# A change to a kernel

A Trainium2 kernel in raw Bass. Each change is traced through the code before it is run; then its result is given, and at the end why.

## The inputs

From the reference program:

~~~python
D_MODEL = 1024
BATCH = 1
SEQ = 512
DEPTH = 2
CHUNK = 64
N_META = 16
N_A_LAYERS = DEPTH // 2
N_B_LAYERS = DEPTH - N_A_LAYERS
S5_GROUP = 16
S5_GROUPS = D_MODEL // S5_GROUP
S5_STATE = 64
S5_MIN_STEP = 1e-3
S5_MAX_STEP = 1e-1
N_HEADS = 16
N_KV_HEADS = 4
HEAD_DIM = 64
GQ = N_HEADS // N_KV_HEADS
WINDOW = 128
WINDOW_CHUNKS = WINDOW // CHUNK
FFN_DIM = 2816
CONV_WIDTH = 3
RMS_EPS = 1e-6
NEG_INF = -1e30
kernel_name = 'yoco_s5_swa_sink_convffn_meta'
_drawn_inputs = setup_inputs
def setup_inputs(seed: int = 0) -> dict:
    key = jax.random.key(seed)
    ks = jax.random.split(key, 24)
    nrm = jax.random.normal
    f32 = jnp.float32
    D, F, G, P, Hc = D_MODEL, FFN_DIM, S5_GROUPS, S5_STATE, S5_GROUP
    qd, kvd = N_HEADS * HEAD_DIM, 2 * N_KV_HEADS * HEAD_DIM
    n_idx = jnp.arange(P, dtype=f32)
    return {
        'x': nrm(ks[0], (BATCH, SEQ, D), f32),
        'meta': nrm(ks[1], (N_META, D), f32),
        's5_norm': 1.0 + 0.02 * nrm(ks[2], (N_A_LAYERS, D), f32),
        's5_lambda_re': -0.5 + 0.01 * nrm(ks[3], (N_A_LAYERS, G, P), f32),
        's5_lambda_im': math.pi * n_idx + 0.01 * nrm(ks[4], (N_A_LAYERS, G, P), f32),
        's5_log_step': jax.random.uniform(ks[5], (N_A_LAYERS, G), f32, math.log(S5_MIN_STEP), math.log(S5_MAX_STEP)),
        's5_b_re': nrm(ks[6], (N_A_LAYERS, G, P, Hc), f32) * (2 * Hc) ** -0.5,
        's5_b_im': nrm(ks[7], (N_A_LAYERS, G, P, Hc), f32) * (2 * Hc) ** -0.5,
        's5_c_re': nrm(ks[8], (N_A_LAYERS, G, Hc, P), f32) * (2 * P) ** -0.5,
        's5_c_im': nrm(ks[9], (N_A_LAYERS, G, Hc, P), f32) * (2 * P) ** -0.5,
        's5_d': nrm(ks[10], (N_A_LAYERS, D), f32),
        's5_w_glu': nrm(ks[11], (N_A_LAYERS, D, 2 * D), f32) * D ** -0.5,
        'kv_norm': 1.0 + 0.02 * nrm(ks[12], (D,), f32),
        'w_kv': nrm(ks[13], (D, kvd), f32) * D ** -0.5,
        'attn_norm': 1.0 + 0.02 * nrm(ks[14], (N_B_LAYERS, D), f32),
        'w_q': nrm(ks[15], (N_B_LAYERS, D, qd), f32) * D ** -0.5,
        'sinks': 0.5 * nrm(ks[16], (N_B_LAYERS, N_HEADS), f32),
        'w_o': nrm(ks[17], (N_B_LAYERS, qd, D), f32) * qd ** -0.5,
        'ffn_norm': 1.0 + 0.02 * nrm(ks[18], (DEPTH, D), f32),
        'ffn_w_up': nrm(ks[19], (DEPTH, D, 2 * F), f32) * D ** -0.5,
        'ffn_conv': nrm(ks[20], (DEPTH, CONV_WIDTH, 2 * F), f32) * CONV_WIDTH ** -0.5,
        'ffn_w_down': nrm(ks[21], (DEPTH, F, D), f32) * F ** -0.5,
        'final_norm': 1.0 + 0.02 * nrm(ks[22], (D,), f32),
    }
def setup_inputs(seed=0):
    import zlib
    import numpy as np
    out = dict(_drawn_inputs(seed))
    spreads = {}
    factors = {'s5_norm': 5.671,
     's5_lambda_re': 8.0,
     's5_b_re': 2.898,
     's5_b_im': 2.92,
     's5_c_re': 2.888,
     's5_c_im': 2.876,
     'kv_norm': 8.0,
     'attn_norm': 8.0,
     'sinks': 4.288,
     'ffn_norm': 2.784,
     'final_norm': 2.825}
    for name, (base, spread) in spreads.items():
        noise = np.random.default_rng([zlib.crc32(name.encode()), seed]).standard_normal(out[name].shape)
        drawn = base * np.exp(spread * noise) if base else spread * noise
        out[name] = __import__('jax').numpy.asarray(drawn.astype(out[name].dtype))
    for name, factor in factors.items():
        out[name] = (out[name] * factor).astype(out[name].dtype)
    return out
~~~

## The kernel

This version passes the check below. Parts that the changes do not touch are left out, as marked.

~~~python
from contextlib import ExitStack
import numpy as np
import concourse.bass as bass
from concourse import mybir
F32 = mybir.dt.float32
F32R = mybir.dt.float32r
I32 = mybir.dt.int32
ACT = mybir.ActivationFunctionType
ALU = mybir.AluOpType
AX = mybir.AxisListType
P = 128
D = 1024
SEQ = 512
META = 16
L = SEQ + META
HALF = L // 2
KD = D // P
FFN = 2816
KF = FFN // P
EPS = 1e-6
G, S, HC = 64, 64, 16
# ... lines 22 to 27 stand in the diff
NQ = NCH + 1
BAND = 2 * CH
KEYS = BAND + META
HD = 64
HEADS = 16
# ... lines 33 to 48 left out
class Chain:
    def __init__(self, eng, sem):
        self.eng, self.sem, self.base, self.moving, self.k = eng, sem, 0, None, 0
    def did(self, ins):
        self.k += 1
        ins.then_inc(self.sem, 1)
        return self.value()
# ... lines 56 to 60 left out
    def sync(self):
        self.eng.wait_ge(self.sem, self.value())
    def link(self, ins):
        self.did(ins)
        self.sync()
# ... lines 66 to 71 left out
def trunk(nc, x, meta, s5_norm, s5_lambda_re, s5_lambda_im, s5_log_step, s5_b_re, s5_b_im, s5_c_re, s5_c_im,
# ... lines 73 to 78 left out
    def at(name, col, cols, dtype=F32):
        assert first + col + cols <= last, name
        return nc.alloc_sbuf_tensor_at(name, [P, cols], dtype, offset=4 * (first + col))
# ... lines 82 to 84 left out
        def put(self, name, cols, dtype=F32):
            assert self.col + cols <= self.end, (name, self.col + cols - self.end)
            t = at(name, self.col, cols, dtype)
            self.col += (cols + 7) // 8 * 8
            return t
    W_RAW, W_SPL = 2 * KS * P, 4 * KS * P
    Z_K = 0
    Z_H = Z_K + 616
    Z_RAW = Z_H + KD * L
    Z_SPL = Z_RAW + W_RAW
    Z_A = Z_SPL + W_SPL
    Z_B = Z_A + 2 * KD * L
    Z_C = Z_B + 2 * KF * L
    C_COLS = last - first - Z_C
    z = Zone(Z_K, Z_H - Z_K)
    ident = z.put("ident", P)
# ... lines 101 to 111 left out
    raw = at("raw", Z_RAW, W_RAW)[:].rearrange("p (b c) -> p b c", b=2)
    zs = Zone(Z_SPL, W_SPL)
    w_hi = zs.put("w_hi", W_SPL // 2, F32R)[:].rearrange("p (b c) -> p b c", b=2)
    w_lo = zs.put("w_lo", W_SPL // 2, F32R)[:].rearrange("p (b c) -> p b c", b=2)
    tiles = lambda t, n: t[:].rearrange("p (k n) -> p k n", k=n)
    za = Zone(Z_A, 2 * KD * L)
    xa_hi = tiles(za.put("xa_hi", KD * L, F32R), KD)
    xa_lo = tiles(za.put("xa_lo", KD * L, F32R), KD)
    zb = Zone(Z_B, 2 * KF * L)
    act_hi = tiles(zb.put("act_hi", KF * L, F32R), KF)
    act_lo = tiles(zb.put("act_lo", KF * L, F32R), KF)
    f32 = lambda ap: ap.bitcast(F32)
    def tile_of(t, m, a=0, b=L):
        return t[:, m, a:b] if isinstance(m, int) else t[:, bass.ds(m, 1), a:b].rearrange("p a n -> p (a n)")
    def column(t, m):
        return t[:, m:m + 1] if isinstance(m, int) else t[:, bass.ds(m, 1)]
# ... lines 128 to 134 stand in the diff
            for r in range(2)]
# ... lines 136 to 157 stand in the diff
    pi = zp.put("pm_int", P, I32)
    lst = zp.put("lst", 2)
    stp = zp.put("stp", 2)
    se = {n: zp.put("se_" + n, 2) for n in ("a", "b", "c", "d")}
    sei = zp.put("se_int", 2, I32)
    g5row = zp.put("g5row", TH)
# ... lines 164 to 167 left out
    win_t = zh.put("win_t", 2 * 2 * 4 * TH)[:].rearrange("p (b r q t h) -> p b r q t h", b=2, r=2, q=4, t=T)
    win = zh.put("win", 2 * 2 * 4 * P)[:].rearrange("p (b r q s) -> p b r q s", b=2, r=2, q=4)
    zr = Zone(Z_RAW, W_RAW)
    bbar = [zr.put(f"bbar{r}", PAIRS * HC)[:].rearrange("p (q h) -> p q h", q=PAIRS) for r in range(2)]
# ... lines 172 to 177 stand in the diff
    zs = Zone(Z_SPL, W_SPL)
    kern = zs.put("kern", 2 * 8 * TH)[:].rearrange("p (b q c) -> p b q c", b=2, q=8)
    zs = Zone(Z_SPL + 4 * TH * 7, W_SPL - 4 * TH * 7)
    bpad = [zs.put(f"bpad{r}", PAIRS * 2 * HC)[:].rearrange("p (q g h) -> p q g h", q=PAIRS, g=2) for r in range(2)]
    zc = Zone(Z_C, C_COLS)
    rinv = zc.put("rinv", L)
# ... lines 184 to 192 left out
    zc = Zone(Z_C + 3 * L + 2 * L, 2 * (L + 2) + 2 * L + L)
# ... lines 194 to 198 left out
    zb = Zone(Z_B, 2 * KF * L)
# ... lines 200 to 205 left out
    za = Zone(Z_A, 2 * KD * L)
# ... lines 207 to 213 left out
    za = Zone(Z_A, 2 * KD * L)
# ... lines 215 to 222 left out
    with ctx:
        sem = lambda name: ctx.enter_context(nc.semaphore(name))
# ... lines 225 to 227 left out
        raw_landed = [sem("raw_landed0"), sem("raw_landed1")]
        hi_done, lo_done, slab_used = sem("hi_done"), sem("lo_done"), sem("slab_used")
        act_chain, dve_chain, pool_chain = sem("act_chain"), sem("dve_chain"), sem("pool_chain")
        consts_set, x_in, par_in, rows_in, b_in, c_in, g5_in, d_in, xt_in = (
            sem(n) for n in ("consts_set", "x_in", "par_in", "rows_in", "b_in", "c_in", "g5_in", "d_in", "xt_in"))
        angles_ready, sincos_ready, par_ready, ssq5_ready, rst5_ready, xn_ready = (
            sem(n) for n in ("angles_ready", "sincos_ready", "par_ready", "ssq5_ready", "rst5_ready", "xn_ready"))
        s5_full = sem("s5_full")
# ... lines 236 to 242 stand in the diff
        glu_x_hi = sem("glu_x_hi")
        glu_sig, glu_mul, ubuf_zero = sem("glu_sig"), sem("glu_mul"), sem("ubuf_zero")
        RES = ("glu", "dn0", "o", "dn1")
        h_done, sq_done, acc_zero, acc_done, x_hi_done, x_lo_done = (
            {p: sem(f"{n}_{p}") for p in RES} for n in ("h_done", "sq_done", "acc_zero", "acc_done", "x_hi_done",
                                                        "x_lo_done"))
        stat_full, stat_read, rinv_ready = (
            {p: sem(f"{n}_{p}") for p in ("glu", "dn0", "o")} for n in ("stat_full", "stat_read", "rinv_ready"))
        UPS = ("up0", "up1")
        up_evicted, tap_done, conv_gate, silu_done, act_done, act_hi_done, act_lo_done = (
            {p: sem(f"{n}_{p}") for p in UPS} for n in ("up_evicted", "tap_done", "conv_gate", "silu_done", "act_done",
                                                        "act_hi_done", "act_lo_done"))
        dint_set, dist_abs, dist_set, pads_zero = (sem(n) for n in ("dint_set", "dist_abs", "dist_set", "pads_zero"))
        kv_evicted, v_full, v_copied, kv_written, k_in, v_in = (
            sem(n) for n in ("kv_evicted", "v_full", "v_copied", "kv_written", "k_in", "v_in"))
        xq_hi_done, xq_lo_done, q_evicted, scores_done, m_ready, exp_done, rden_ready, p_ready = (
            sem(n) for n in ("xq_hi_done", "xq_lo_done", "q_evicted", "scores_done", "m_ready", "exp_done",
                             "rden_ready", "p_ready"))
        pt_full, pt_copied, pv_done, ao_hi_done, ao_lo_done = (
            sem(n) for n in ("pt_full", "pt_copied", "pv_done", "ao_hi_done", "ao_lo_done"))
        hg_done, ot_full, ot_copied, fin_full, fin_rms, fin_rinv, scaled_act, scaled_dve, written = (
# ... lines 264 to 273 stand in the diff
        def full_wait(eng, name):
            eng.wait_ge(s5_full, fill_of[name] + 1)
        def copied_wait(eng, name):
            n = fill_of[name]
            eng.wait_ge(s5_free[n % 4], n // 4 + 1)
        def frees(ins, name):
            ins.then_inc(s5_free[fill_of[name] % 4], 1)
        @block.sync
        def _(sp):
            dma = sp.dma_start
            dma(pm["lr"][0:PAIRS, :], s5_lambda_re[0].rearrange("(q t) s -> q (t s)", t=2)).then_inc(par_in, 16)
            dma(pm["li"][0:PAIRS, :], s5_lambda_im[0].rearrange("(q t) s -> q (t s)", t=2)).then_inc(par_in, 16)
            dma(lst[0:PAIRS, :], s5_log_step[0].rearrange("(q t) -> q t", t=2)).then_inc(par_in, 16)
            dma(xc[0:2, :], meta.rearrange("(c t) d -> c (t d)", t=T)).then_inc(x_in, 16)
            dma(xc[2:NC, :], x[0].rearrange("(c t) d -> c (t d)", t=T)).then_inc(x_in, 16)
            for t in range(T):
                dma(g5row[0:G, t * HC:(t + 1) * HC], s5_norm[0].rearrange("(g h) -> g h", g=G)).then_inc(g5_in, 16)
            for n, g in enumerate((ffn_norm[0], kv_norm, attn_norm[0], ffn_norm[1], final_norm)):
                dma(grow[n * KD:(n + 1) * KD, :], g.rearrange("(k p) -> k p", p=P)).then_inc(rows_in, 16)
# ... lines 293 to 295 left out
            dma(sinkrow[:, :], sinks[0].partition_broadcast(P)).then_inc(rows_in, 16)
            for r, b in enumerate((s5_b_re, s5_b_im)):
                dma(braw[r], b[0].rearrange("(q t) s h -> (t s) q h", t=2)).then_inc(b_in, 16)
            for r, c in enumerate((s5_c_re, s5_c_im)):
                for t in range(2):
                    dma(craw[r][:, :, t, :],
                        c[0].rearrange("g h s -> (g h) s").rearrange("(r q) s -> q r s", r=KD)).then_inc(c_in, 16)
# ... lines 303 to 312 stand in the diff
                for t in range(T):
                    for g2 in range(2):
                        dma(toep[t * HC:(t + 1) * HC, 16 * b:16 * (b + 1), t * HC:TH].rearrange(
                                "p (q g) c -> p q g c", g=2)[:, :, g2],
                            kern[g2 * HC:(g2 + 1) * HC, b % 2, :, 0:TH - t * HC]).then_inc(toep_in[b], 16)
            def load(buf, src, nk, split):
                if split is not None:
# ... lines 320 to 327 stand in the diff
                with sp.Fori(start, turns) as i:
                    cols = [sp.snap(i * (2 * P) + c) for c in (0, other, P, other + P)]
                    split = [sp.snap(i * 4 + (base + n - 1)) for n in range(4)]
                    for n in range(4):
                        load(n % 2, w[:, :, bass.ds(cols[n], P)], KD, split[n])
            def down(w, base):
                with sp.Fori(0, KD) as i:
                    col = sp.snap(i * P)
# ... lines 336 to 408 left out
        def _(act):
            chain = Chain(act, act_chain)
            run = nc.scalar.activation
# ... lines 412 to 426 left out
            for t in range(T):
                if t >= 2:
                    chain.wait(chain.value() - 1)
# ... lines 430 to 432 left out
            run(ssq5[0:NC, :], ssq5[0:NC, :], ACT.Sqrt, scale=1.0 / D, bias=eps[0:NC, :]).then_inc(ssq5_ready, 1)
            act.wait_ge(rst5_ready, 1)
            for t in range(T):
                run(xn[0:NC, :, t, :], xc[0:NC, t * D:(t + 1) * D].rearrange("c (g h) -> c g h", g=G), ACT.Copy,
                    scale=rst5[0:NC, t:t + 1]).then_inc(xn_ready, 1)
            for r in range(2):
                name = f"c{r}"
                full_wait(act, name)
                for t in range(2):
                    part = slice(t * S, (t + 1) * S)
                    ins = run(cpow[r][part, :, 0, :].rearrange("p (b x) h -> p b x h", b=2),
# ... lines 444 to 474 stand in the diff
                    full_wait(act, f"t{k - 2}")
                for half in range(2):
                    ins = run(gy[0:NC, k % 2].rearrange("c t (b g h) -> c b g t h", b=2, h=HC)[:, half],
# ... lines 478 to 491 stand in the diff
                    act.wait_ge(acc_done[p], m - 1)
                run(sq[:, par, :], tile_of(h, m), ACT.Square).then_inc(sq_done[p], 1)
                if g is not None:
                    mi = m if isinstance(m, int) else act.snap(m)
                    run(tile_of(xa_hi, mi), tile_of(h, mi), ACT.Copy, scale=column(gain(g), mi)
                        ).then_inc(x_hi_done[p], 1)
            def rms(p):
                act.wait_ge(stat_full[p], 1)
                run(halves(rinv[:, :]), acc_of(3), ACT.Sqrt, scale=1.0 / D, bias=eps[:, :]).then_inc(stat_read[p], 1)
            def gate(m, par):
# ... lines 502 to 504 left out
                run(halves(sig[:, par, :]), acc_of(2 * par + 1), ACT.Sigmoid).then_inc(glu_sig, 1)
# ... lines 506 to 639 left out
            if runs("dn1"):
# ... lines 641 to 644 left out
                for n in (0, 2):
                    run(otok[:, n, :], otok[:, n, :], ACT.Copy, scale=rinv[:, n:n + 1]).then_inc(scaled_act, 1)
        @block.tensor
        def _(pe):
            mm, tr = nc.tensor.matmul, nc.tensor.transpose
            def begin(name):
                n = fill_of[name]
                if n >= 4:
                    pe.wait_ge(s5_free[n % 4], n // 4)
                return slot[n % 4]
            pe.wait_ge(consts_set, 1)
            pe.wait_ge(par_ready, 1)
            pe.wait_ge(g5_in, 16 * T)
            pe.wait_ge(rows_in, 16 * 7)
# ... lines 659 to 664 stand in the diff
                ins = tr(ps[:, 0, 232 + n * 4 * KF:232 + (n + 1) * 4 * KF], crow[0:4 * KF, n * P:(n + 1) * P],
                         ident[0:4 * KF, 0:4 * KF])
            ins.then_inc(s5_full, 1)
            pe.wait_ge(c_in, 64)
            for r in range(2):
                ps = begin(f"c{r}")
# ... lines 671 to 673 left out
                ins.then_inc(s5_full, 1)
            pe.wait_ge(xn_ready, T)
            for b in range(8):
                ps = begin(f"u{b}")
                for n in range(8):
                    ins = tr(ps[:, n // 4, (n % 4) * NC:(n % 4 + 1) * NC], xn[0:NC, 8 * b + n].rearrange("c t h -> c (t h)"),
# ... lines 680 to 685 stand in the diff
                    for q in range(4):
# ... lines 687 to 709 stand in the diff
                    q = 8 * b + n
                    for r in range(2):
# ... lines 712 to 725 stand in the diff
                ps = begin(f"y{k}")
                for n in range(8):
                    g, u = 8 * k + n, 2 * k + n // 4
                    if n % 4 == 0:
                        pe.wait_ge(zpad_ready, u + 1)
                    o = ps[0:NC, n // 4, (n % 4) * TH:(n % 4 + 1) * TH]
                    mm(o, u5[:, g, :], toep[:, g, :], start=True, stop=False)
                    for r in range(2):
                        ins = mm(o, zpad[:, u % 3, (n // 2) % 2, n % 2, r, :],
                                 cpow[r][:, g // 2, 1:T + 1, :].rearrange("p k h -> p (k h)"),
                                 start=False, stop=r == 1)
                    if n == 3:
                        ins.then_inc(zpad_used, 1)
                ins.then_inc(s5_full, 1)
            def operand(k):
                copied_wait(pe, f"y{k}")
                ps = begin(f"t{k}")
# ... lines 743 to 754 stand in the diff
                for k in range(nk):
                    if ready is not None:
                        ready(k)
                    for n, (w, xx) in enumerate(((w_hi, x_hi), (w_hi, x_lo), (w_lo, x_hi))):
                        for half, (a, b) in enumerate(((0, cut), (cut, L))):
                            ins = mm(slot[dst][:, half, 0:b - a], w[:, buf, k * P:(k + 1) * P], xx[:, k0 + k, a:b],
# ... lines 761 to 823 left out
            def attention():
# ... lines 825 to 852 left out
                def heads(j, hp, e, ahead):
# ... lines 854 to 868 left out
                    def product(t):
                        pe.wait_ge(pt_copied, hp * GRP + (t + 1))
                        for n in range(GRP):
                            blk = GRP * t + n
                            for half in range(2):
                                part = slice(half * HD, (half + 1) * HD)
# ... lines 875 to 950 left out
        def _(dve):
            chain = Chain(dve, dve_chain)
            tt, ts, stt = nc.vector.tensor_tensor, nc.vector.tensor_scalar, nc.vector.scalar_tensor_tensor
            copy = nc.vector.tensor_copy
# ... lines 955 to 972 left out
            def cmul(o, a, b, tmp):
                tt(o[0], a[0], b[0], ALU.mult)
                tt(tmp[0], a[1], b[1], ALU.mult)
                tt(o[1], a[0], b[1], ALU.mult)
                chain.did(tt(tmp[1], a[1], b[0], ALU.mult))
                chain.sync()
                tt(o[0], o[0], tmp[0], ALU.subtract)
                chain.did(tt(o[1], o[1], tmp[1], ALU.add))
                chain.sync()
# ... lines 982 to 1024 left out
            nc.vector.reciprocal(rst5[0:NC, :], ssq5[0:NC, :]).then_inc(rst5_ready, 1)
            full_wait(dve, "par")
            ps = fslot("par")
            for r in range(2):
                copy(lpow[r][:, 1, :], ps[:, 0, r * PAIRS:(r + 1) * PAIRS])
# ... lines 1030 to 1035 stand in the diff
                copy(sink[part, :], sinkrow[part, :].rearrange("p (a b) -> p a b", b=2)[:, :, half])
            last = copy(conv_w[:, :], ps[:, 0, 232:232 + 12 * KF])
# ... lines 1038 to 1055 stand in the diff
                    ins = copy(bpad[r][part, :, g2, :], bbar[r][part, :, :])
            ins.then_inc(bpad_ready, 1)
            def in_map(b):
                if b >= 2:
                    full_wait(dve, f"w{b - 2}")
# ... lines 1061 to 1067 stand in the diff
                tt(o[1], lp[0], bb[1], ALU.mult)
                link(tt(tmp[1], lp[1], bb[0], ALU.mult))
                tt(o[0], o[0], tmp[0], ALU.subtract)
                tt(o[1], o[1], tmp[1], ALU.add).then_inc(win_t_ready, 1)
                dve.wait_ge(win_t_ready, b + 1)
            dve.wait_ge(xn_ready, T)
            in_map(0)
            in_map(1)
            for b in range(8):
                full_wait(dve, f"u{b}")
                g8 = slice(8 * b, 8 * b + 8)
                frees(tt(u5[:, g8, :].rearrange("p (a g) c -> p a g c", a=2),
# ... lines 1080 to 1110 stand in the diff
                for half in range(2):
                    view = lambda t: t[:, k, :].rearrange("p (c b t) -> p b t c", b=2, t=T // 2)[:, half]
# ... lines 1113 to 1128 stand in the diff
                tt(hm, acc_of(e), hm, ALU.add).then_inc(h_done[p], 1)
                if g is not None:
                    dve.wait_ge(x_hi_done[p], m + 1)
                    stt(tile_of(xa_lo, m), tile_of(h, m), column(gain(g), m), f32(tile_of(xa_hi, m)),
                        ALU.mult, ALU.subtract).then_inc(x_lo_done[p], 1)
            def inverse_rms(p, scaled=False):
# ... lines 1135 to 1137 left out
                if scaled:
                    ts(rinv8[:, :], rinv[:, :], HD ** -0.5, None, ALU.mult).then_inc(rinv_ready[p], 1)
# ... lines 1140 to 1155 left out
            def up(p, l, before):
# ... lines 1157 to 1178 left out
                par = [0]
# ... lines 1180 to 1191 left out
            def attention():
# ... lines 1193 to 1203 left out
                def q_out(hp, e):
# ... lines 1205 to 1207 left out
                    for x in range(2):
                        part = slice(x * HD, (x + 1) * HD)
# ... lines 1210 to 1291 left out
        def _(pool):
            chain = Chain(pool, pool_chain)
            link = chain.link
            tt, ts, memset = nc.gpsimd.tensor_tensor, nc.gpsimd.tensor_scalar, nc.gpsimd.memset
# ... lines 1296 to 1301 left out
            pool.wait_ge(consts_set, 1)
            link(tt(diag2[0:2 * HC, :], ident[0:2 * HC, 0:HC], ident[0:2 * HC, HC:2 * HC], ALU.add))
            tt(dskip[0:2 * HC], drow[0:2 * HC], diag2[0:2 * HC, None, :].to_broadcast([2 * HC, PAIRS, HC]), ALU.mult
               ).then_inc(dskip_ready, 1)
# ... lines 1306 to 1318 stand in the diff
                link(tt(o[0], o[0], tmp, ALU.add))
# ... lines 1320 to 1335 stand in the diff
                   ).then_inc(lo_done, 1)
            def add_square(p, m, par):
                pool.wait_ge(sq_done[p], m + 1)
                if isinstance(m, int) and m == 0:
# ... lines 1340 to 1342 left out
                tt(acc[:, :], acc[:, :], sq[:, par, :], ALU.add).then_inc(acc_done[p], 1)
# ... lines 1344 to 1380 left out
            def down(p, base, nxt):
                def tile(m, e, last):
                    if is0(m):
                        pool.wait_ge(act_done[{"dn0": "up0", "dn1": "up1"}[p]], KF)
                        if p == "dn0":
                            pool.wait_ge(stat_full["glu"], 1)
                            d = dint[:, :].rearrange("p (n j) -> p n j", n=NQ)
                            for half in range(2):
                                part = slice(half * CH, (half + 1) * CH)
# ... lines 1390 to 1476 left out
~~~

## The check

Each version is built for the chip and then run in the instruction-level simulator with its race detector on. The run must end, and the outputs must be finite and agree with the reference within bounds. A version can fail by a data race, a semaphore race, a deadlock, NaN or inf, wrong values, a read of memory that it has not written, or a refusal by the build. The simulator fills memory that was never written with NaN and refuses most reads of bytes that still belong to an earlier tile.

## Change 1, to the kernel above

~~~diff
--- before.py
+++ after.py
@@ -22,6 +22,7 @@
 T = 8
 NC = L // T
 PAIRS = G // 2
+NV = NC - 1
 TH = T * HC
 CH = 64
 NCH = SEQ // CH
@@ -128,7 +129,6 @@
     za = Zone(Z_A, 2 * KD * L)
     xc = za.put("xc", T * D)
     za = Zone(Z_A, 2 * KD * L)
-    xt = za.put("xt", 5 * D)
     zb = Zone(Z_B, 2 * KF * L)
     u5 = zb.put("u5", G * NC)[:].rearrange("p (g c) -> p g c", g=G)
     cpow = [zb.put(f"cpow{r}", PAIRS * (T + 1) * HC)[:].rearrange("p (q k h) -> p q k h", q=PAIRS, k=T + 1)
@@ -136,22 +136,23 @@
     toep = zb.put("toep", G * TH)[:].rearrange("p (g c) -> p g c", g=G)
     xn = at("xn", Z_B + G * NC + 2 * PAIRS * (T + 1) * HC, G * TH)[:].rearrange(
         "p (g t h) -> p g t h", g=G, t=T)
-    dtmp = [zb.put(f"dtmp{n}", 512) for n in range(2)]
-    ptmp = zb.put("ptmp", 4 * (T + 1) * HC)
+    zpad = zb.put("zpad", 3 * 8 * NC)[:].rearrange("p (u q g r c) -> p u q g r c", u=3, q=2, g=2, r=2)
+    Z_ZPAD = zb.col - 3 * 8 * NC
+    ltmp = [at(f"ltmp{n}", Z_ZPAD + 512 * n, 512) for n in range(2)]
+    xt = at("xt", Z_B + G * NC + 2 * PAIRS * (T + 1) * HC, 4 * D)
+    xt_meta = at("xt_meta", Z_B + G * NC + PAIRS * (T + 1) * HC, D)
+    dtmp = [at(f"dtmp{n}", Z_A + 14 * L + 520 * n, 520) for n in range(2)]
     zc = Zone(Z_C, C_COLS)
-    zst = zc.put("zst", 2 * PAIRS * NC)[:].rearrange("p (q r c) -> p q r c", q=PAIRS, r=2)
+    phase = zc.put("phase", PAIRS * 2 * NV)[:].rearrange("p (q r c) -> p q r c", q=PAIRS, r=2)
+    zrot = zc.put("zrot", 2 * 8 * NV)[:].rearrange("p (b q r c) -> p b q r c", b=2, q=4, r=2)
     gy = zc.put("gy", 2 * T * P)[:].rearrange("p (b t c) -> p b t c", b=2, t=T)
     lpow = [zc.put(f"lpow{r}", PAIRS * (T + 1))[:].rearrange("p (k q) -> p k q", k=T + 1) for r in range(2)]
     coef = [zc.put(f"coef{r}", PAIRS) for r in range(2)]
-    l8a = zc.put("l8a", 2 * PAIRS)[:].rearrange("p (q r) -> p q r", r=2)
-    l8b = zc.put("l8b", 2 * PAIRS)[:].rearrange("p (q r) -> p q r", r=2)
-    st1 = zc.put("st1", 2 * PAIRS)[:].rearrange("p (q r) -> p q r", r=2)
-    st2 = zc.put("st2", 2 * PAIRS)[:].rearrange("p (q r) -> p q r", r=2)
+    rho = zc.put("rho", PAIRS)
+    ph = [zc.put(f"ph{n}", 2 * PAIRS)[:].rearrange("p (r q) -> p r q", r=2) for n in range(2)]
     gain5 = zc.put("gain5", G)
     ssq5 = zc.put("ssq5", T)
     rst5 = zc.put("rst5", T)
-    zpad = at("zpad", Z_B + G * NC + 2 * PAIRS * (T + 1) * HC + G * TH, 3 * 8 * NC)[:].rearrange(
-        "p (u q g r c) -> p u q g r c", u=3, q=2, g=2, r=2)
     zp = Zone(Z_C, 2 * PAIRS * NC)
     pm = {n: zp.put("pm_" + n, P) for n in ("lr", "li", "ar", "ai", "r", "th", "n", "s", "c", "a", "b", "d",
                                             "lbr", "lbi", "cr", "ci")}
@@ -172,6 +173,7 @@
     dskip = zr.put("dskip", PAIRS * HC)[:].rearrange("p (q h) -> p q h", q=PAIRS)
     drow = zr.put("drow", PAIRS * HC)[:].rearrange("p (q h) -> p q h", q=PAIRS)
     diag2 = zr.put("diag2", HC)
+    ptmp = zr.put("ptmp", 4 * T * HC)
     zs = Zone(Z_SPL, W_SPL)
     braw = [zs.put(f"braw{r}", PAIRS * HC)[:].rearrange("p (q h) -> p q h", q=PAIRS) for r in range(2)]
     craw = [zs.put(f"craw{r}", KD * 2 * S)[:].rearrange("p (r t s) -> p r t s", r=KD, t=2) for r in range(2)]
@@ -236,7 +238,7 @@
         s5_free = [sem(f"s5_free{n}") for n in range(4)]
         lpow_ready, cpow_ready, dskip_ready, toep_zero = (
             sem(n) for n in ("lpow_ready", "cpow_ready", "dskip_ready", "toep_zero"))
-        win_t_ready, scan_done, kern_d_ready = (sem(n) for n in ("win_t_ready", "scan_done", "kern_d_ready"))
+        win_t_ready, kern_d_ready = (sem(n) for n in ("win_t_ready", "kern_d_ready"))
         bpad_ready, zpad_zero, zpad_ready, zpad_used = (
             sem(n) for n in ("bpad_ready", "zpad_zero", "zpad_ready", "zpad_used"))
         toep_in = [sem(f"toep_in{b}") for b in range(4)]
@@ -264,10 +266,11 @@
             sem(n) for n in ("hg_done", "ot_full", "ot_copied", "fin_full", "fin_rms", "fin_rinv", "scaled_act",
                              "scaled_dve", "written"))
         block = ctx.enter_context(nc.Block())
-        fills = (["par", "c0", "c1"] + [f"u{b}" for b in range(8)]
-                 + [name for b in range(8) for name in (f"w{b}", f"v{b}")]
-                 + [f"g{b}" for b in range(4)] + [f"h{k}" for k in range(KD)]
-                 + ["y0"] + [name for k in range(1, KD) for name in (f"y{k}", f"t{k - 1}")] + [f"t{KD - 1}"])
+        fills = ["par", "c0", "c1"] + [f"u{b}" for b in range(8)]
+        for b in range(8):
+            fills += [f"w{b}", f"v{b}"] + [f"g{b // 2}"] * (b % 2 == 0)
+            fills += [f"y{b - 2}"] * (b >= 2) + [f"t{b - 3}"] * (b >= 3)
+        fills += ["y6", "t5", "y7", "t6", "h0", "h1", "h2", "h3", "t7", "h4", "h5", "h6", "h7"]
         fill_of = {name: n for n, name in enumerate(fills)}
         fslot = lambda name: slot[fill_of[name] % 4]
         N_FILLS = [len([n for n in range(len(fills)) if n % 4 == k]) for k in range(4)]
@@ -303,10 +306,6 @@
             for g2 in range(2):
                 dma(drow[g2 * HC:(g2 + 1) * HC], s5_d[0].rearrange("(q g h) -> g q h", g=2, h=HC)[g2].partition_broadcast(HC)
                     ).then_inc(d_in, 16)
-            full_wait(sp, "u7")
-            dma(xt[:, 0:4 * D].rearrange("p (n d) -> p n d", n=4), x[0].rearrange("(n p) d -> p n d", p=P)
-                ).then_inc(xt_in, 16)
-            dma(xt[0:META, 4 * D:5 * D], meta).then_inc(xt_in, 16)
             sp.wait_ge(toep_zero, 1)
             for b in range(4):
                 sp.wait_ge(kern_d_ready, b + 1)
@@ -320,8 +319,12 @@
                     sp.wait_ge(hi_done, split)
                     sp.wait_ge(lo_done, split)
                 dma(raw[:, buf, 0:nk * P].rearrange("p (k c) -> p k c", k=nk), src).then_inc(raw_landed[buf], 16)
+            sp.wait_ge(win_t_ready, 8)
             load(0, glu_v[:, :, 0:P], KD, None)
             load(1, glu_v[:, :, D:D + P], KD, None)
+            full_wait(sp, "y3")
+            dma(xt[:, :].rearrange("p (n d) -> p n d", n=4), x[0].rearrange("(n p) d -> p n d", p=P)).then_inc(xt_in, 16)
+            dma(xt_meta[0:META, :], meta).then_inc(xt_in, 16)
             load(0, glu_v[:, :, P:2 * P], KD, 1)
             load(1, glu_v[:, :, D + P:D + 2 * P], KD, 2)
             def two_streams(w, start, turns, other, base):
@@ -444,31 +447,18 @@
                               fslot(name)[part, :, :].rearrange("p b (x t h) -> p b x t h", t=2, h=HC)[:, :, :, t, :],
                               ACT.Copy, scale=(1.0, -1.0)[r])
                 frees(ins, name)
-            for b in range(8):
+            def input_map(b):
                 name = f"w{b}"
                 full_wait(act, name)
-                ins = run(win[:, b % 2].rearrange("p r q s -> p r (q s)"), fslot(name)[:, :, :], ACT.Copy)
-                frees(ins, name)
-            for b in range(4):
+                frees(run(win[:, b % 2].rearrange("p r q s -> p r (q s)"), fslot(name)[:, :, :], ACT.Copy), name)
+            def kernels(b):
                 name = f"g{b}"
                 full_wait(act, name)
                 if b >= 2:
                     act.wait_ge(toep_in[b - 2], 32 * T)
                 frees(run(kern[0:2 * HC, b % 2].rearrange("p (a q) c -> p a (q c)", a=2), fslot(name)[0:2 * HC, :, :],
                           ACT.Copy), name)
-            for k in range(KD):
-                name = f"h{k}"
-                full_wait(act, name)
-                run(h[:, k, 0:META + 2 * P], fslot(name)[:, 0, 0:META + 2 * P], ACT.Copy)
-                frees(run(h[:, k, META + 2 * P:L], fslot(name)[:, 1, 0:2 * P], ACT.Copy), name)
-            def glu_operand(k):
-                name = f"t{k}"
-                full_wait(act, name)
-                for half in range(2):
-                    ins = run(xa_hi[:, k, :].rearrange("p (c b t) -> p b t c", b=2, t=T // 2)[:, half],
-                              fslot(name)[:, half, 0:4 * NC].rearrange("p (t c) -> p t c", t=4), ACT.Copy)
-                ins.then_inc(glu_x_hi, 1)
-            for k in range(KD):
+            def gelu(k):
                 name = f"y{k}"
                 full_wait(act, name)
                 if k >= 2:
@@ -478,14 +468,39 @@
                               fslot(name)[0:NC, half, :].rearrange("p (g t h) -> p g t h", g=4, t=T),
                               ACT.Gelu_apprx_tanh)
                 frees(ins, name)
-                if k == 0:
-                    for b in range(4):
-                        act.wait_ge(toep_in[b], 32 * T)
-                    act.wait_ge(raw_landed[0], 16)
-                    run(w_hi[:, 0, 0:KD * P], raw[:, 0, 0:KD * P], ACT.Copy).then_inc(hi_done, 1)
-                if k >= 1:
-                    glu_operand(k - 1)
-            glu_operand(KD - 1)
+            def glu_operand(k):
+                name = f"t{k}"
+                full_wait(act, name)
+                for half in range(2):
+                    ins = run(xa_hi[:, k, :].rearrange("p (c b t) -> p b t c", b=2, t=T // 2)[:, half],
+                              fslot(name)[:, half, 0:4 * NC].rearrange("p (t c) -> p t c", t=4), ACT.Copy)
+                ins.then_inc(glu_x_hi, 1)
+            def stream(k):
+                name = f"h{k}"
+                full_wait(act, name)
+                run(h[:, k, 0:META + 2 * P], fslot(name)[:, 0, 0:META + 2 * P], ACT.Copy)
+                frees(run(h[:, k, META + 2 * P:L], fslot(name)[:, 1, 0:2 * P], ACT.Copy), name)
+            for b in range(8):
+                input_map(b)
+                if b % 2 == 0:
+                    kernels(b // 2)
+                if b >= 2:
+                    gelu(b - 2)
+                if b >= 3:
+                    glu_operand(b - 3)
+            gelu(6)
+            glu_operand(5)
+            gelu(7)
+            glu_operand(6)
+            for b in range(4):
+                act.wait_ge(toep_in[b], 32 * T)
+            act.wait_ge(raw_landed[0], 16)
+            run(w_hi[:, 0, 0:KD * P], raw[:, 0, 0:KD * P], ACT.Copy).then_inc(hi_done, 1)
+            for k in (0, 2):
+                stream(k)
+            glu_operand(7)
+            for k in (4, 6):
+                stream(k)
             def residual(p, m, par, g):
                 act.wait_ge(h_done[p], m + 1)
                 if not isinstance(m, int) or m >= 2:
@@ -659,6 +674,8 @@
             ps = begin("par")
             for n, name in enumerate(("lbr", "lbi", "cr", "ci")):
                 tr(ps[:, 0, n * PAIRS:(n + 1) * PAIRS], pm[name][0:PAIRS, :], ident[0:PAIRS, 0:PAIRS])
+            for n, name in enumerate(("r", "c", "s")):
+                tr(ps[:, 1, n * PAIRS:(n + 1) * PAIRS], pm[name][0:PAIRS, :], ident[0:PAIRS, 0:PAIRS])
             tr(ps[:, 0, 128:128 + G], g5row[0:G, :], ident[0:G, 0:G])
             tr(ps[:, 0, 192:192 + 5 * KD], grow[0:5 * KD, :], ident[0:5 * KD, 0:5 * KD])
             for n in range(3):
@@ -680,6 +697,8 @@
                              ident[0:NC, 0:NC])
                 ins.then_inc(s5_full, 1)
             for b in range(8):
+                copied_wait(pe, f"u{b}")
+            def input_map(b):
                 pe.wait_ge(win_t_ready, b + 1)
                 ps = begin(f"w{b}")
                 for r in range(2):
@@ -687,23 +706,18 @@
                         ins = tr(ps[:, r, q * P:(q + 1) * P],
                                  win_t[:, b % 2, r, q].rearrange("p t h -> p (t h)"), ident[:, :])
                 ins.then_inc(s5_full, 1)
+            def additions(b):
                 copied_wait(pe, f"w{b}")
-                if b == 0:
-                    for n in range(8):
-                        copied_wait(pe, f"u{n}")
                 ps = begin(f"v{b}")
                 for q in range(4):
                     for r in range(2):
                         for t in range(2):
-                            col = ((q % 2) * 2 + r) * (NC - 1)
-                            ins = mm(ps[t * S:(t + 1) * S, q // 2, col:col + NC - 1],
+                            col = ((q % 2) * 2 + r) * NV
+                            ins = mm(ps[t * S:(t + 1) * S, q // 2, col:col + NV],
                                      win[:, b % 2, r, q, t * S:(t + 1) * S],
-                                     u5[:, 2 * (4 * b + q) + t, 0:NC - 1], start=True, stop=True)
+                                     u5[:, 2 * (4 * b + q) + t, 0:NV], start=True, stop=True)
                 ins.then_inc(s5_full, 1)
-            copied_wait(pe, "c0")
-            copied_wait(pe, "c1")
-            pe.wait_ge(bpad_ready, 1)
-            for b in range(4):
+            def kernels(b):
                 pe.wait_ge(cpow_ready, 2 * b + 2)
                 ps = begin(f"g{b}")
                 for n in range(8):
@@ -712,14 +726,6 @@
                         ins = mm(ps[0:2 * HC, n // 4, (n % 4) * TH:(n % 4 + 1) * TH],
                                  bpad[r][:, q].rearrange("p g h -> p (g h)"),
                                  cpow[r][:, q, 0:T, :].rearrange("p k h -> p (k h)"), start=r == 0, stop=r == 1)
-                ins.then_inc(s5_full, 1)
-            pe.wait_ge(xt_in, 32)
-            for k in range(KD):
-                ps = begin(f"h{k}")
-                tr(ps[:, 0, 0:META], xt[0:META, 4 * D + k * P:4 * D + (k + 1) * P], ident[0:META, 0:META])
-                for n in range(4):
-                    col = (META, META + P, 0, P)[n]
-                    ins = tr(ps[:, n // 2, col:col + P], xt[:, n * D + k * P:n * D + (k + 1) * P], ident[:, :])
                 ins.then_inc(s5_full, 1)
             def outputs(k):
                 pe.wait_ge(toep_in[k // 2], 32 * T)
@@ -743,12 +749,36 @@
                 for t in range(T):
                     ins = tr(ps[:, t // 4, (t % 4) * NC:(t % 4 + 1) * NC], gy[0:NC, k % 2, t, :], ident[0:NC, 0:NC])
                 ins.then_inc(s5_full, 1)
-            pe.wait_ge(scan_done, NC - 1)
-            outputs(0)
-            for k in range(1, KD):
-                outputs(k)
-                operand(k - 1)
-            operand(KD - 1)
+            def stream(k):
+                ps = begin(f"h{k}")
+                tr(ps[:, 0, 0:META], xt_meta[0:META, k * P:(k + 1) * P], ident[0:META, 0:META])
+                for n in range(4):
+                    col = (META, META + P, 0, P)[n]
+                    ins = tr(ps[:, n // 2, col:col + P], xt[:, n * D + k * P:n * D + (k + 1) * P], ident[:, :])
+                ins.then_inc(s5_full, 1)
+            for b in range(8):
+                input_map(b)
+                additions(b)
+                if b == 0:
+                    copied_wait(pe, "c0")
+                    copied_wait(pe, "c1")
+                    pe.wait_ge(bpad_ready, 1)
+                if b % 2 == 0:
+                    kernels(b // 2)
+                if b >= 2:
+                    outputs(b - 2)
+                if b >= 3:
+                    operand(b - 3)
+            outputs(6)
+            operand(5)
+            outputs(7)
+            operand(6)
+            pe.wait_ge(xt_in, 32)
+            for k in range(4):
+                stream(k)
+            operand(7)
+            for k in range(4, KD):
+                stream(k)
             def slab(s, buf, dst, x_hi, x_lo, k0=0, nk=KD, opens=True, closes=True, ready=None, cut=HALF):
                 pe.wait_ge(hi_done, s + 1)
                 pe.wait_ge(lo_done, s + 1)
@@ -1030,6 +1060,8 @@
                 copy(coef[r][:, :], ps[:, 0, (2 + r) * PAIRS:(3 + r) * PAIRS])
                 nc.vector.memset(lpow[r][:, 0, :], 1.0 - r)
             copy(gain5[:, :], ps[:, 0, 128:128 + G])
+            copy(rho[:, :], ps[:, 1, 0:PAIRS])
+            copy(ph[0], ps[:, 1, PAIRS:3 * PAIRS].rearrange("p (r q) -> p r q", r=2))
             copy(gains[:, :], ps[:, 0, 192:192 + 5 * KD])
             for half in range(2):
                 part = slice(half * CH, (half + 1) * CH)
@@ -1038,18 +1070,15 @@
             frees(last, "par")
             copied_wait(dve, "par")
             for n in (1, 2, 4):
-                tmp = [dtmp[r][:, 0:n * PAIRS].rearrange("p (k q) -> p k q", k=n) for r in range(2)]
+                tmp = [ltmp[r][:, 0:n * PAIRS].rearrange("p (k q) -> p k q", k=n) for r in range(2)]
                 cmul([lpow[r][:, n + 1:2 * n + 1, :] for r in range(2)], [lpow[r][:, 1:n + 1, :] for r in range(2)],
                      [lpow[r][:, n:n + 1, :].to_broadcast([P, n, PAIRS]) for r in range(2)], tmp)
-            nc.vector.memset(zst[:, :, :, 0], 0.0)
-            for r in range(2):
-                copy(l8a[:, :, r], lpow[0][:, T, :])
-                ins = ts(l8b[:, :, r], lpow[1][:, T, :], (-1.0, 1.0)[r], None, ALU.mult)
-            ins.then_inc(lpow_ready, 1)
+            tt(rho[:, :], rho[:, :], rho[:, :], ALU.mult).then_inc(lpow_ready, 1)
+            dve.wait_ge(lpow_ready, 1)
             dve.wait_ge(b_in, 32)
             cmul([bbar[r][:, :, :] for r in range(2)],
                  [coef[r][:, :, None].to_broadcast([P, PAIRS, HC]) for r in range(2)], braw,
-                 [dtmp[r][:, :].rearrange("p (q h) -> p q h", q=PAIRS) for r in range(2)])
+                 [ltmp[r][:, :].rearrange("p (q h) -> p q h", q=PAIRS) for r in range(2)])
             for r in range(2):
                 for g2 in range(2):
                     part = slice(g2 * S, (g2 + 1) * S)
@@ -1061,7 +1090,7 @@
                 lp = [lpow[r][:, T - 1::-1, 4 * b:4 * b + 4].rearrange("p t q -> p q t")[:, :, :, None]
                       .to_broadcast([P, 4, T, HC]) for r in range(2)]
                 bb = [bbar[r][:, 4 * b:4 * b + 4, None, :].to_broadcast([P, 4, T, HC]) for r in range(2)]
-                tmp = [dtmp[r][:, :].rearrange("p (q t h) -> p q t h", q=4, t=T) for r in range(2)]
+                tmp = [dtmp[r][:, 0:512].rearrange("p (q t h) -> p q t h", q=4, t=T) for r in range(2)]
                 o = [win_t[:, b % 2, r] for r in range(2)]
                 tt(o[0], lp[0], bb[0], ALU.mult)
                 tt(tmp[0], lp[1], bb[1], ALU.mult)
@@ -1080,31 +1109,61 @@
                          fslot(f"u{b}")[:, :, 0:4 * NC].rearrange("p a (g c) -> p a g c", g=4),
                          gain5[:, g8].rearrange("p (a g) -> p a g", a=2)[:, :, :, None].to_broadcast([P, 2, 4, NC]),
                          ALU.mult), f"u{b}")
-            for b in range(8):
-                full_wait(dve, f"v{b}")
-                frees(copy(zst[:, 4 * b:4 * b + 4, :, 1:NC].rearrange("p (a q) r c -> p a (q r) c", a=2),
-                           fslot(f"v{b}")[:, :, 0:4 * (NC - 1)].rearrange("p a (x c) -> p a x c", x=4)), f"v{b}")
-                if b + 2 < 8:
-                    in_map(b + 2)
-            copied_wait(dve, "v7")
-            chain.sync()
-            for c in range(NC - 1):
-                cur, nxt = zst[:, :, :, c], zst[:, :, :, c + 1]
-                tt(st1, l8a, cur, ALU.mult)
-                link(tt(st2, l8b, cur[:, :, 1::-1], ALU.mult))
-                link(tt(st1, st1, st2, ALU.add))
-                tt(nxt, nxt, st1, ALU.add).then_inc(scan_done, 1)
-                dve.wait_ge(scan_done, c + 1)
-            def pad_states(u):
-                if u >= 3:
-                    if (u - 3) % 2 == 0:
-                        dve.wait_ge(zpad_used, (u - 3) // 2 + 1)
-                    else:
-                        full_wait(dve, f"y{(u - 3) // 2}")
-                for g2 in range(2):
-                    part = slice(g2 * S, (g2 + 1) * S)
-                    ins = copy(zpad[part, u % 3, :, g2], zst[part, 2 * u:2 * u + 2])
-                ins.then_inc(zpad_ready, 1)
+            for n in range(3):
+                if n < 2:
+                    chain.did(tt(rho[:, :], rho[:, :], rho[:, :], ALU.mult))
+                src = [ph[n % 2][:, r, :] for r in range(2)]
+                dst = [ph[1 - n % 2][:, r, :] for r in range(2)] if n < 2 else [phase[:, :, r, 0] for r in range(2)]
+                cmul(dst, src, src, [dtmp[r][:, 0:PAIRS] for r in range(2)])
+            def phases(q0):
+                pq = phase[:, q0:q0 + PAIRS // 2]
+                n = 1
+                while n < NV:
+                    m = min(n, NV - n)
+                    cmul([pq[:, :, r, n:n + m] for r in range(2)], [pq[:, :, r, 0:m] for r in range(2)],
+                         [pq[:, :, r, n - 1:n].to_broadcast([P, PAIRS // 2, m]) for r in range(2)],
+                         [dtmp[r][:, 0:m * PAIRS // 2].rearrange("p (q c) -> p q c", c=m) for r in range(2)])
+                    n += m
+            ab = [dtmp[r][:, :].rearrange("p (q r c) -> p q r c", q=4, r=2) for r in range(2)]
+            def turn(q0, n):
+                return [phase[:, q0:q0 + n, r, None, :].to_broadcast([P, n, 2, NV]) for r in range(2)]
+            def scan(b):
+                name, z = f"v{b}", zrot[:, b % 2]
+                full_wait(dve, name)
+                for a in range(2):
+                    cs, q2 = turn(4 * b + 2 * a, 2), slice(2 * a, 2 * a + 2)
+                    v = fslot(name)[:, a, 0:4 * NV].rearrange("p (q r c) -> p q r c", q=2, r=2)
+                    tt(ab[0][:, q2], v, cs[0], ALU.mult)
+                    ins = tt(ab[1][:, q2], v[:, :, 1::-1, :], cs[1], ALU.mult)
+                frees(ins, name)
+                copied_wait(dve, name)
+                tt(z[:, :, 0], ab[0][:, :, 0], ab[1][:, :, 0], ALU.add)
+                link(tt(z[:, :, 1], ab[0][:, :, 1], ab[1][:, :, 1], ALU.subtract))
+                for q in range(4):
+                    for r in range(2):
+                        ins = nc.vector.tensor_tensor_scan(
+                            z[:, q, r, :], rho[:, 4 * b + q:4 * b + q + 1].to_broadcast([P, NV]), z[:, q, r, :],
+                            0.0, ALU.mult, ALU.add)
+                chain.did(ins)
+            def states(b):
+                z, cs = zrot[:, b % 2], turn(4 * b, 4)
+                chain.sync()
+                tt(ab[0], z, cs[0], ALU.mult)
+                link(tt(ab[1], z[:, :, 1::-1, :], cs[1], ALU.mult))
+                for u in (2 * b, 2 * b + 1):
+                    if u >= 3:
+                        if (u - 3) % 2 == 0:
+                            dve.wait_ge(zpad_used, (u - 3) // 2 + 1)
+                        else:
+                            full_wait(dve, f"y{(u - 3) // 2}")
+                    q2 = slice(2 * (u % 2), 2 * (u % 2) + 2)
+                    for g2 in range(2):
+                        part = slice(g2 * S, (g2 + 1) * S)
+                        o = zpad[part, u % 3, :, g2]
+                        tt(o[:, :, 0, 1:NC], ab[0][part, q2, 0], ab[1][part, q2, 0], ALU.subtract)
+                        ins = tt(o[:, :, 1, 1:NC], ab[0][part, q2, 1], ab[1][part, q2, 1], ALU.add)
+                    ins.then_inc(zpad_ready, 1)
+                dve.wait_ge(zpad_ready, 2 * b + 2)
             def glu_x_low(k):
                 name = f"t{k}"
                 dve.wait_ge(glu_x_hi, k + 1)
@@ -1113,16 +1172,29 @@
                     ins = tt(view(xa_lo), fslot(name)[:, half, 0:4 * NC].rearrange("p (t c) -> p t c", t=4),
                              f32(view(xa_hi)), ALU.subtract)
                 frees(ins, name)
+            def stream(k):
+                name = f"h{k}"
+                full_wait(dve, name)
+                copy(h[:, k, 0:META + 2 * P], fslot(name)[:, 0, 0:META + 2 * P])
+                frees(copy(h[:, k, META + 2 * P:L], fslot(name)[:, 1, 0:2 * P]), name)
+            phases(0)
             dve.wait_ge(zpad_zero, 1)
-            for u in range(3):
-                pad_states(u)
-            for k in range(KD):
-                for u in (2 * k + 3, 2 * k + 4):
-                    if u < 2 * KD:
-                        pad_states(u)
-                if k >= 1:
-                    glu_x_low(k - 1)
-            glu_x_low(KD - 1)
+            for b in range(8):
+                if b == 4:
+                    phases(PAIRS // 2)
+                scan(b)
+                if b + 2 < 8:
+                    in_map(b + 2)
+                states(b)
+                if b >= 3:
+                    glu_x_low(b - 3)
+            glu_x_low(5)
+            glu_x_low(6)
+            for k in (1, 3):
+                stream(k)
+            glu_x_low(7)
+            for k in (5, 7):
+                stream(k)
             def update(p, m, e, g, last_slab):
                 dve.wait_ge(slab_used, last_slab)
                 hm = halves(tile_of(h, m))
@@ -1306,13 +1378,13 @@
             pool.wait_ge(lpow_ready, 1)
             copied_wait(pool, "c0")
             copied_wait(pool, "c1")
-            for b in range(8):
+            def output_maps(b):
                 q4 = slice(4 * b, 4 * b + 4)
                 c0 = [cpow[r][:, q4, 0, None, :].to_broadcast([P, 4, T, HC]) for r in range(2)]
                 lp = [lpow[r][:, 1:T + 1, q4].rearrange("p k q -> p q k")[:, :, :, None].to_broadcast([P, 4, T, HC])
                       for r in range(2)]
                 o = [cpow[r][:, q4, 1:T + 1, :] for r in range(2)]
-                tmp = ptmp[:, 0:4 * T * HC].rearrange("p (q k h) -> p q k h", q=4, k=T)
+                tmp = ptmp[:, :].rearrange("p (q k h) -> p q k h", q=4, k=T)
                 tt(o[0], c0[0], lp[0], ALU.mult)
                 link(tt(tmp, c0[1], lp[1], ALU.mult))
                 tt(o[1], c0[1], lp[0], ALU.mult)
@@ -1320,16 +1392,23 @@
                 link(tt(tmp, c0[0], lp[1], ALU.mult))
                 tt(o[1], o[1], tmp, ALU.subtract).then_inc(cpow_ready, 1)
                 pool.wait_ge(cpow_ready, b + 1)
+            def skip(b):
+                copied_wait(pool, f"g{b}")
+                kd = kern[0:2 * HC, b % 2, :, 0:HC]
+                tt(kd, kd, dskip[0:2 * HC, 8 * b:8 * (b + 1), :], ALU.add).then_inc(kern_d_ready, 1)
+            output_maps(0)
+            output_maps(1)
+            pool.wait_ge(bpad_ready, 1)
+            memset(zpad, 0.0).then_inc(zpad_zero, 1)
             for b in range(8):
                 copied_wait(pool, f"u{b}")
             memset(toep[:, :, :], 0.0).then_inc(toep_zero, 1)
-            pool.wait_ge(win_t_ready, 8)
-            memset(zpad, 0.0).then_inc(zpad_zero, 1)
             pool.wait_ge(dskip_ready, 1)
-            for b in range(4):
-                copied_wait(pool, f"g{b}")
-                kd = kern[0:2 * HC, b % 2, :, 0:HC]
-                tt(kd, kd, dskip[0:2 * HC, 8 * b:8 * (b + 1), :], ALU.add).then_inc(kern_d_ready, 1)
+            for b in range(2, 8):
+                output_maps(b)
+                if b % 2 == 0:
+                    skip(b // 2 - 1)
+            skip(3)
             def low(s, buf, nk):
                 pool.wait_ge(hi_done, s + 1)
                 tt(w_lo[:, buf, 0:nk * P], raw[:, buf, 0:nk * P], f32(w_hi[:, buf, 0:nk * P]), ALU.subtract
~~~

### Trace

1. The hunks in order.
 - NV = 65 is added (L = 528, T = 8, NC = 66).
 - `xt` (4·D) moves to the `toep`/`xn` columns and `xt_meta` to cpow[1]; `zpad` comes from `zb.put`; `ltmp` overlays `zpad`; `dtmp` sits at Z_A + 14L; `ptmp` is in the raw zone.
 - Zone C: `phase`, `zrot`, `rho`, `ph` replace `zst`, `l8a`, `l8b`, `st1`, `st2`.
 - `scan_done` is removed and `fills` is reordered.
 - SP: the xt loads move after "y3"; `win_t_ready` 8 comes before the GLU loads.
 - ScalarE, TensorE: loops are interleaved. TensorE transposes "r","c","s" into bank 1 of "par".
 - VectorE: the scan is done by rotation and `tensor_tensor_scan`; the h copies are split between ScalarE and VectorE.
 - GpSimd: `output_maps` and `skip` are interleaved, and the `zpad` memset moves earlier.

2. Fill order. The list is par 0, c0 1, c1 2, u0..u7 3..10, w0 11, v0 12, g0 13, w1 14, v1 15, w2 16, v2 17, g1 18, y0 19, w3 20, v3 21, y1 22, t0 23, w4 24, v4 25, g2 26, y2 27, t1 28, w5 29, v5 30, y3 31, t2 32, w6 33, v6 34, g3 35, y4 36, t3 37, w7 38, v7 39, y5 40, t4 41, y6 42, t5 43, y7 44, t6 45, h0..h3 46..49, t7 50, h4..h7 51..54. TensorE at b = 3 issues w3, v3, y1, t0; at b = 4, w4, v4, g2, y2, t1. The tail is outputs(6), operand(5), outputs(7), operand(6), four streams, operand(7), four streams. These match, so the single `s5_full` count stays in fill order.

3. Does each fill get one free? w by ScalarE, v by VectorE, g and y by ScalarE, t by VectorE in `glu_x_low`. h: ScalarE takes 0, 2, 4, 6 and VectorE 1, 3, 5, 7. Every name is freed once. `copied_wait` counts frees per slot, and fill n + 4 begins only after n is freed, so increments in a slot are ordered even when engines differ.

4. Circular waits, b = 0. TensorE: w0 needs `win_t_ready` 1; v0 needs w0 copied; g0 needs `cpow_ready` 2 and `bpad_ready`. GpSimd: output_maps(0), (1) need `lpow_ready` and c0, c1 copied; ScalarE copies those before input_map(0). VectorE's scan(0) waits on v0, issued before g0. No circle.
 `toep_in[0]` for y0 at b = 2: SP needs `toep_zero` and `kern_d_ready` 1. GpSimd's skip(0) follows output_maps(2) and waits on g0 copied. g1 needs `cpow_ready` 4; GpSimd runs output_maps(3) after skip(0). skip(1) follows output_maps(4) and needs g1, which precedes y0 on TensorE. g2 needs cpow 6: maps 5 follows skip(1). g3 needs cpow 8: maps 7 after skip(2), which needs g2. Linear.

5. `zpad` flow. states(b) waits for u = 2b, 2b + 1. For u = 3, (u − 3) % 2 = 0: `zpad_used` ≥ 1, given by y0 at n = 3. y0 needs `zpad_ready` 1 and 2, produced by states(0). y0 is issued at TensorE b = 2, after w2, v2, g1. VectorE at b = 1 runs scan(1), in_map(3), states(1). Does in_map(3) or states(1) block what y0 needs? in_map(3) waits for w1 full, issued earlier. states(1): u = 2 is free, u = 3 waits for y0's first half. TensorE before y0: w2 needs `win_t_ready` 3, from in_map(2) in b = 0; slot 16 % 4 = 0 needs v0's slot (fill 12) freed; v2 (17) needs g0 (13) freed by ScalarE; g1 (18) needs w1 (14); y0 (19) needs v1 (15), freed by scan(1) before states(1). So y0 issues.
 b = 2: scan(2) needs v2, issued before y0. in_map(4) waits for w2. states(2): u = 4 waits full y0, which needs `zpad_ready` 2; u = 5 needs `zpad_used` 2 from y1, which needs ready for u = 2 and, after n = 3, u = 3. TensorE before y1: w3 needs in_map(3), done; w3 (20) reuses v2's neighbour w2 (16), freed by ScalarE; v3 (21) needs v2 (17), freed in scan(2); y1 (22) needs g1 (18). Also toep_in[0] covers k = 0, 1. Fine.
 b = 3: scan(3), in_map(5) after w3, states(3): u = 6 full y1, u = 7 `zpad_used` 3 from y2; y2 (27) follows t0 (23), w4, v4, g2. t0 needs y0 gelu'd and slot of y0. w4 (24) needs w3... 24 % 4 = 0, fill 20 = w3, ScalarE. v4 (25) needs v3 (21), freed in scan(3). g2 (26) needs y1 (22), ScalarE gelu(1). y2 (27) needs t0 (23) freed. t0 is freed by `glu_x_low(0)`, which VectorE runs at b = 3 *after* states(3).

6. Is that circle real? states(3) handles u = 6, then u = 7. For u = 7: (7 − 3) % 2 = 0, so `zpad_used` ≥ (4 // 2) + 1 = 3. Recheck the increments: "if n == 3" in outputs(k) increments once per k, so 3 means y2. y2's n = 3 matmuls must have run. begin("y2"): n = 27, waits `s5_free[3]` ≥ 27 // 4 = 6. Slot 3 fills: 3 (u0), 7 (u4), 11 (w0), 15 (v1), 19 (y0), 23 (t0): six fills, so t0 must be freed.

7. Recheck of the mapping of u and of state. u = 5 has (5 − 3) % 2 = 0 and waits for `zpad_used` 2; zpad slot 5 % 3 = 2 was last used by u = 2, read by y1 at n = 0..3 (u = 2k), consistent. u = 7 reuses slot 1, last u = 4, read by y2's first half, consistent with 3. 

8. The circle, followed on both queues. VectorE at b = 3: scan(3) passes, in_map(5) passes (w3 is full), states(3) u = 6 passes on y1, then u = 7 waits `zpad_used` ≥ 3. The call `glu_x_low(b - 3)`, holding `frees(ins, name)` for t0, stands later in the same Python order. The DVE queue is in order (the Trainium skill's VectorE state page, and its tensor page's strict FIFO), so that free cannot overtake the wait. TensorE at b = 4: w4, v4, g2 pass, then `begin("y2")` waits for six frees of slot 3. Frees given there: u0, u4, w0, v1, y0 = 5. The sixth is t0's.

9. Could any other increment meet either wait? `zpad_used` is raised only under "if n == 3" in `outputs`, once per k; y0 and y1 give 2. `s5_free[3]` is raised only by `frees`, and ScalarE's `glu_operand` raises `glu_x_hi` alone. No other source is printed.

10. Remaining places, briefly.
 - Zone B: u5 4224 + cpow 9216 + toep 8192 + zpad 1584 = 23216 columns of 2·22·528 = 23232; it fits.
 - `dtmp` ends at 7392 + 1040 = 8432 of 8448. Its columns are xa_lo for k = 6, 7, written only by later VectorE work.
 - Raw zone: bbar 1024, dskip 512, drow 512, diag2 16, ptmp 512 give 2576; the zone's KS is on a left-out line.
 - Zone C grows by 880 columns; its total depends on the left-out `first` and `last`.
 - `ltmp` under `zpad`: GpSimd's memset waits `bpad_ready`, which follows the bbar product. The memset also covers column 0 of each state, which states(b) skips (1:NC).
 - `xt` over `toep`: SP waits "y3" only, while y4..y7 still read `toep[:, g, :]` for g ≥ 32. `xt` covers 4096 of the 8192 columns, groups 0..31, exactly y0..y3; this closes. `xt_meta` covers 1024 columns of cpow[1], pairs 0..7 at 144 each, with y0..y3 reading pairs 0..15; closed too.

11. Forecast. The wait of states(3) on y2 and the wait of y2 on t0's free hold each other on every schedule, as both sit in in-order queues. The forecast is a hang at VectorE's b = 3, before any output; no certain fault earlier than it was found in the printed lines.

Verdict before the run: it deadlocks (chance of passing: 4 in 100).

### Result

The version deadlocked.

~~~text
DeadlockException: Deadlock detected!
simulate(): machine quiescent with 12 timeline(s) still parked — deadlock:
  Core 0: PE waits for ACT, ACT waits for PE.
  The program has branches, so an instruction said to be still to come may never run.
  Core 0: PE is stuck at I-2157 (EventSemaphore, just before kernel.py:738): s5_free3 (Sem127) is 5 and must be >= 6. ACT I-679 (Activation, kernel.py:467) would add 1, but comes 2 instructions after I-677, where ACT is stuck; 7 more instructions would add to it.
  Core 0: ACT is stuck at I-677 (EventSemaphore, just before kernel.py:467): s5_full (Sem123) is 27 and must be >= 28. PE I-2182 (Matmult, kernel.py:740) would add 1, but comes 24 instructions after I-2157, where PE is stuck; 27 more instructions would add to it.
  Core 0: DVE is stuck at I-6742 (TensorTensor, kernel.py:1163): zpad_used (Sem137) is 2 and must be >= 3. PE I-2169 (Ma
~~~

## Trying a fix

Step 8 found this fault. PE's s5_free3, 5 of 6, is its `begin("y2")`; DVE's zpad_used, 2 of 3, is u = 7. ACT at 27 of 28 waits behind PE for y2. The message is cut inside DVE's line. The t0 free must precede states(3), as t2's must precede states(5).

~~~diff
--- before.py
+++ after.py
@@ -1186,7 +1186,7 @@
                 if b + 2 < 8:
                     in_map(b + 2)
-                states(b)
                 if b >= 3:
                     glu_x_low(b - 3)
+                states(b)
             glu_x_low(5)
             glu_x_low(6)
~~~

Operand t(b - 3) needs only y(b - 3), already padded by states(b - 3); on TensorE it follows y(b - 2), which needs states(b - 2). Both precede the moved call, so it cannot wait on states(b). Slots 27 and 36 then get t0 and t2 freed. Early low halves write xa_lo tiles 0 to 4, clear of `dtmp` in tiles 6 and 7. Recounting through fill 54 finds no circle; hidden races or left-out readers remain the risk. Chance of passing: 82 in 100.

The patched version passed the check.

The run confirms that the patched lines close the deadlock and that no later fault shows in the simulator; the patched version was not run on a chip. The patch cures the fault and keeps the change, but `states(b)` now waits for ScalarE's copy of t(b − 3). The same line serves b = 5, so no other place is left. The forecast's "needs only y(b - 3)" is false: `begin(f"t{k}")` also waits for its slot's previous fill. Its "Slots 27 and 36" are fills: y2 is fill 27 in slot 3, after t0, and y4 is fill 36 in slot 0, after t2.

## Why change 1 failed

The rule that decides the case comes from the code's own waits and an in-order VectorE queue, which the skill pages state: an engine must not wait for a later fill of a slot while that slot's missing free stands behind the wait in its own queue.

Before the change, `pad_states` for 2k + 3 and 2k + 4 stood ahead of `glu_x_low(k - 1)`. At k = 1 these were u = 5 and 6, which wait for y1 alone. The pad for u = 7 came at k = 2, after `glu_x_low(0)`. The old fill order also kept y2 off t0's slot: y2 was fill 42, after h7 in fill 38, and each later y took the slot of y(k − 2), which ScalarE frees. The change removed both protections. A chip would hang too, since the semaphores and queue order are the kernel's own; not run.

The trace in hindsight. Step 8 decided it, with steps 6, 7 and 9 holding the numbers that the message then printed. The message's "PE waits for ACT" does not name the missing free: ACT's I-679 would free y2 itself, which cannot come before y2 is filled, so the sixth count has to be t0's, from VectorE. Step 10 gives `dtmp`'s columns to xa_lo alone and leaves out `xc`, whose 8192 columns from Z_A cover those from 7392 to 8191; `dve.wait_ge(xn_ready, T)` ahead of `in_map(0)` closes that overlay. Step 10 left the Zone C and raw-zone totals open because `first`, `last` and `KS` are on left-out lines. The build went through, so space did not stop it. The `xt` overlay lies past the stall, since its loads wait for y3, so the failing run does not settle it; the `ltmp` overlay lies before the stall, since y0 and y1 already read `zpad`. The patched version, which keeps both, passed.

To carry over. When stages are interleaved over a rotating pool of PSUM slots, list for each in-order engine which frees stand behind each wait, and check that no wait needs a later fill of a slot whose free stands behind that same wait.
